# A change to a kernel

A Trainium2 kernel in raw Bass. Each change is traced through the code before it is run; then its result is given, and at the end why.

## The inputs

From the reference program:

~~~python
D_MODEL = 1024
BATCH = 1
SEQ = 256
DEPTH = 2
GRID_W = 64
CTX_LEN = 256
N_MIXERS = 3
NORM_EPS = 1e-6
CHUNK = 64
GLA_HEADS = 4
GLA_KEY = D_MODEL // 2
GLA_VAL = D_MODEL
GLA_DK = GLA_KEY // GLA_HEADS
GLA_DV = GLA_VAL // GLA_HEADS
GLA_RANK = 16
GLA_GATE_NORM = 16.0
GLA_IN = 2 * GLA_KEY + 2 * GLA_VAL + 2 * GLA_RANK
RW_HEAD = 64
RW_HEADS = D_MODEL // RW_HEAD
RW_DECAY_LORA = 64
RW_A_LORA = 64
RW_G_LORA = 160
RW_GN_EPS = 64e-5
MB_INNER = 2 * D_MODEL
MB_HEADDIM = 64
MB_HEADS = MB_INNER // MB_HEADDIM
MB_GROUPS = 4
MB_HPG = MB_HEADS // MB_GROUPS
MB_STATE = 128
MB_BC = MB_GROUPS * MB_STATE
MB_CONV_W = 5
MB_CONV_CH = MB_INNER + 2 * MB_BC
MB_IN = 2 * MB_INNER + 2 * MB_BC + 2 * MB_HEADS
D_FF = 2816
N_EXPERTS = 8
TOP_K = 2
D_FF_EXPERT = 3584
N_GLA = len(range(0, DEPTH, N_MIXERS))
N_RWKV = len(range(1, DEPTH, N_MIXERS))
N_MAMBA = len(range(2, DEPTH, N_MIXERS))
N_DENSE = len(range(0, DEPTH, 2))
N_MOE = len(range(1, DEPTH, 2))
~~~

The reference program's inputs, by name, type and shape:

~~~text
x: float32 [1, 256, 1024]
c: float32 [1, 1024]
ctx: float32 [1, 256, 1024]
c_ctx: float32 [1024]
mod_w: float32 [2, 1024, 6144]
mod_b: float32 [2, 6144]
norm_g: float32 [2, 4, 1024]
gla_w_in: float32 [1, 1024, 3104]
gla_w_g2: float32 [1, 2, 16, 512]
gla_b_g: float32 [1, 2, 512]
gla_norm_g: float32 [1, 256]
gla_w_out: float32 [1, 1024, 1024]
rw_mu: float32 [1, 6, 1024]
rw_w_rkv: float32 [1, 3, 1024, 1024]
rw_w_o: float32 [1, 1024, 1024]
rw_w0: float32 [1, 2, 1024]
rw_w1: float32 [1, 2, 1024, 64]
rw_w2: float32 [1, 2, 64, 1024]
rw_a0: float32 [1, 2, 1024]
rw_a1: float32 [1, 2, 1024, 64]
rw_a2: float32 [1, 2, 64, 1024]
rw_g1: float32 [1, 1024, 160]
rw_g2: float32 [1, 160, 1024]
rw_k_k: float32 [1, 1024]
rw_k_a: float32 [1, 1024]
rw_r_k: float32 [1, 16, 64]
rw_ln_g: float32 [1, 1024]
rw_ln_b: float32 [1, 1024]
mb_w_in: float32 [0, 1024, 5184]
mb_conv_w: float32 [0, 5, 3072]
mb_conv_b: float32 [0, 3072]
mb_dt_bias: float32 [0, 2, 32]
mb_a_log: float32 [0, 2, 32]
mb_d: float32 [0, 32]
mb_norm_g: float32 [0, 2048]
mb_w_out: float32 [0, 2048, 1024]
ff_w_gu: float32 [1, 1024, 5632]
ff_w_d: float32 [1, 2816, 1024]
moe_router: float32 [1, 1024, 8]
moe_w_gu: float32 [1, 8, 1024, 7168]
moe_w_d: float32 [1, 8, 3584, 1024]
~~~

## The kernel

This version passes the check below. Parts that the changes do not touch are left out, as marked.

~~~python
import concourse.bass as bass
from concourse import mybir
from contextlib import ExitStack
import numpy as np
F32 = mybir.dt.float32
ALU = mybir.AluOpType
ACT = mybir.ActivationFunctionType
AX = mybir.AxisListType
P = 128
D = 1024
KT = D // P
SEG = 256
TOK = 2 * SEG
CH = 64
NCH = TOK // CH
EPS = 1e-6
GH, GDK, GDV, GRANK = 4, 128, 256, 16
# ... lines 18 to 20 left out
RING = 6
SLOT = 2048
PACKS = [[("mod_b", 96), ("c", 8), ("c_ctx", 8), ("gla_b_g", 8), ("gla_norm_g", 2)],
         [("norm_g", 64), ("rw_mu", 48), ("rw_w0", 16)],
         [("rw_a0", 16), ("rw_k_k", 8), ("rw_k_a", 8), ("rw_r_k", 8), ("rw_ln_g", 8), ("rw_ln_b", 8)]]
VEC = {}
# ... lines 27 to 29 left out
        VEC[_name] = _n * P + _row
        _row += _rows
HP = D // P
SC = SEG // CH
GW = 64
GRK = 160
DECAY = float(np.exp(-0.5))
N_MASKS = 2 * (5 + 6 * 2 * 2)
NE, FE = 8, 3584
# ... lines 39 to 41 left out
GCOLS = 896
# ... lines 43 to 47 left out
def hybrid_backbone(nc, A, out):
    ctx = ExitStack()
    with ctx:
        def sb(name, cols):
            return ctx.enter_context(nc.sbuf_tensor(name, [P, cols], F32))
        def sem(name):
            return ctx.enter_context(nc.semaphore(name))
        X = sb("x_stream", KT * TOK)[:, :].rearrange("p (k t) -> p k t", k=KT)
        ARENA = 32000
        ring_arena = sb("ring_arena", RING * SLOT + ARENA)
        ring, arena = ring_arena[:, 0:RING * SLOT], ring_arena[:, RING * SLOT:]
        vecs = sb("vecs", 3 * P)
# ... lines 60 to 67 left out
        sq = sb("sq", 2 * TOK)
        std = sb("std", TOK)
        rstd = sb("rstd", TOK)
        ntmp = sb("ntmp", 2 * TOK)
        banks = ctx.enter_context(nc.psum_tensor("banks", [P, 8 * 512], F32))
        ps = [banks[:, 512 * i:512 * i + 512] for i in range(8)]
        def at(off, *dims):
            n = 1
            for d in dims:
                n *= d
            assert off + n <= ARENA, (off, n)
            v = arena[:, off:off + n]
            if len(dims) == 2:
                return v.rearrange("p (a b) -> p a b", a=dims[0])
            if len(dims) == 3:
                return v.rearrange("p (a b c) -> p a b c", a=dims[0], b=dims[1])
            return v
# ... lines 85 to 89 left out
        K = at(6144, GH, TOK)
        V = at(8192, 4, GVAL)
        O1 = at(8192, KT, TOK)
        R = at(12288, KT, TOK)
# ... lines 94 to 103 left out
        ST = at(20480, 2, GDV)
        KC = at(29248, GH, TOK)
        QD, KI = [QF, Q], [KF, K]
        csil = [at(31744, KT, 32), at(22528, KT, 32)]
        mod_rows = [ntmp[:, 512 * (r % 2):512 * (r % 2) + 512] if r < 3 else at(21504 + 512 * (r % 2), 512) for r in range(6)]
        H2 = at(0, KT, TOK)
        HID = at(4096, FT, TOK)
        SIL = at(15360, 4, TOK)
        O2 = at(17408, KT, TOK)
        KK, KEY = at(0, SC, HP, CH), at(2048, SC, HP, CH)
        AA = [at(4096 + 2048 * d, SC, HP, CH) for d in range(2)]
# ... lines 115 to 122 stand in the diff
        LW1, LA1, LG1 = at(25088, KT, P), at(26112, KT, P), at(27136, KT, GRK)
        LW2, LA2 = at(28416, D), at(29440, D)
        G1 = at(30464, SEG)
        G2 = masks2[0:GRK - P, 0:SEG]
        LM = [[at(30720 + 64 * (2 * m + q), CH) for q in range(2)] for m in range(6)]
        STRICT = [at(30720 + 64 * (12 + q), CH) for q in range(2)]
# ... lines 129 to 144 stand in the diff
            WORK[d]["e2"] = WORK[d]["sum"]
            WORK[d]["e3"] = X[:, :, CH * (2 + d):CH * (2 + d) + CH]
            WORK[d]["ST"] = X[:, :, CH * d:CH * d + CH]
        U1 = at(4096, SC, HP, CH)
        GW2A, GW2B = at(18432, D), at(19456, D)
        O3 = at(20480, KT, SEG)
# ... lines 151 to 174 left out
        S = {n: sem(n) for n in (
# ... lines 176 to 194 left out
        def second_items(eng, item):
            eng.wait_ge(S["route"], 1)
            with eng.Fori(0, MORE_ITEMS) as x:
                over = eng.value_load(more_i[0:1, bass.ds(x, 1)], min_val=0, max_val=1)
                n = eng.value_load(more_i[0:1, bass.ds(x + MORE_ITEMS, 1)], min_val=NE, max_val=NE + MORE_ITEMS)
                with eng.If(over > 0):
                    item(x, n)
# ... lines 202 to 207 stand in the diff
            return slice(SEG * sg, SEG * sg + SEG)
# ... lines 209 to 214 stand in the diff
        gu_in = [sem(f"gu_in{i}") for i in range(GU_RING)]
        wd_in = [sem(f"wd_in{i}") for i in range(WD_RING)]
        N_SMALL = 2
        def cols256(w, n, width=256):
            v = w.rearrange("(k p) n -> p k n", p=P)
            return [v[:, :, i * 256:i * 256 + width] for i in range(n)]
        chunks, frees, first = [], [], {}
        def stream(name, views, said, start, step):
            first[name] = len(chunks)
            for i, v in enumerate(views):
                chunks.append(v)
                frees.append((S[said], start + step * (i + 1)))
# ... lines 227 to 241 left out
        ffa, ffb = cols256(A["ff_w_gu"][0][:, 0:DFF], 11), cols256(A["ff_w_gu"][0][:, DFF:2 * DFF], 11)
# ... lines 243 to 245 left out
        stream("ff_d", [A["ff_w_d"][0].rearrange("(k p) n -> p k n", p=P)[:, 2 * i:2 * i + 2, :] for i in range(11)], "ffd", 0, 1)
        stream("mod5", mod_rounds(1, 2), "mod_mm", 40, 1)
        rkv = A["rw_w_rkv"][0]
        PJ1 = [49, 49 + 50]
        PROJ_END = [49 + 50, 49 + 50 + 60]
        KEY_PJ = [p + 34 for p in PJ1]
        MIX_DONE = [PJ1[sg] + n for sg, ns in enumerate(((1, 18, 42, 50), (1, 18, 42, 50, 58, 60))) for n in ns]
        for sg in range(2):
            for n, name in ((1, "k"), (2, "v"), (0, "r"))[:2 + sg]:
# ... lines 255 to 270 stand in the diff
            def value(self, lat, i, name):
                n = len(self.steps[lat])
# ... lines 273 to 279 stand in the diff
            return v.rearrange("p (k n) -> p k n", k=k)
        def arrived(eng, cid):
            eng.wait_ge(w_in[cid % RING], 16 * (cid // RING + 1))
        block = ctx.enter_context(nc.Block())
        @block.sync
        def _(sp):
            for n, name in enumerate(("ctx", "x")):
                sp.dma_start(x_tm[:, 2 * n:2 * n + 2, :],
                             A[name][0].rearrange("(t p) d -> p t d", p=P)).then_inc(S["x_in"], 16)
            for n, pack in enumerate(PACKS):
                row = 0
                for name, rows in pack:
                    v = A[name]
# ... lines 293 to 296 left out
                    sp.dma_start(packs[row:row + rows, n, :], v.rearrange("(r c) -> r c", c=P)).then_inc(S["vec_in"], 16)
                    row += rows
            for cid, src in enumerate(chunks):
                if cid >= RING:
                    sp.wait_ge(*frees[cid - RING])
                for lat, name in enumerate(("rw_k1", "rw_o")):
                    if cid == first[name]:
                        for d in range(2):
                            sp.wait_ge(dv_s[d], DVS.before(lat, SC))
                kk, cc = src.shape[1], src.shape[2]
                dst = ring[:, (cid % RING) * SLOT:(cid % RING) * SLOT + kk * cc].rearrange("p (k n) -> p k n", k=kk)
                sp.dma_start(dst, src).then_inc(w_in[cid % RING], 16)
                if cid == RING - 1:
# ... lines 310 to 312 left out
                    for d in range(2):
                        sp.dma_start(W2[16 * d:16 * d + 16, d, :], A["gla_w_g2"][0, d]).then_inc(S["small_in"], 16)
            gu, wd = A["moe_w_gu"][0], A["moe_w_d"][0]
            def expert(e, n):
                for g in range(GROUPS):
                    for half in range(2):
                        col = half * FE + GCOLS * g
                        for kp in range(4):
                            u = 8 * g + 4 * half + kp
                            src = gu[e, 256 * kp:256 * kp + 256, col:col + GCOLS].rearrange("(k p) n -> p k n", p=P)
                            sp.wait_ge(S["gu_used"], GU_UNITS * n + u + 1)
                            sp.dma_start(gu_slots[u % GU_RING].rearrange("p (k n) -> p k n", k=2), src).then_inc(gu_in[u % GU_RING], 16)
                for u in range(WD_UNITS):
                    src = wd[e, SEG * u:SEG * u + SEG, :].rearrange("(k p) n -> p k n", p=P)
# ... lines 327 to 338 left out
        def _(pool):
            g = nc.gpsimd
            n = [0]
            def link(ins):
                n[0] += 1
                ins.then_inc(S["p_chain"], 1)
                pool.wait_ge(S["p_chain"], n[0])
# ... lines 346 to 367 left out
            for q in range(2):
                rows = slice(CH * q, CH * q + CH)
                def select(v, op, base, mult, pattern):
                    g.affine_select(out=v[rows], in_=v[rows], compare_op=op, fill=0.0, base=base,
                                    pattern=pattern, channel_multiplier=mult).then_inc(S["masks1"], 1)
                    count[0] += 1
# ... lines 374 to 380 stand in the diff
                    link(g.memset(HEAD_ONES[CH:P, CH:P], 1.0))
                select(STRICT[0], ALU.is_gt, 0, -1, [[1, CH]])
                select(STRICT[1], ALU.is_gt, 0, 1, [[-1, CH]])
                select(INCL[0], ALU.is_ge, 0, -1, [[1, CH]])
                select(INCL[1], ALU.is_ge, 0, 1, [[-1, CH]])
                select(EYE2, ALU.is_equal, 0, 1, [[-1, CH]])
                for m in range(6):
                    h, b, nb = 2 ** m, 2 ** (m + 1), CH // 2 ** (m + 1)
                    for w in range(2):
                        cols = LM[m][w].rearrange("p (n z) -> p n z", z=b)
                        link(g.memset(cols[rows, :, (0 if w == 0 else h):(h if w == 0 else b)], 0.0))
# ... lines 392 to 395 left out
            for sg in range(2):
                if sg == 1:
                    for d in range(2):
                        pool.wait_ge(pe_s[d], PES.before(0, SC))
                        pool.wait_ge(dv_s[d], DVS.before(0, SC))
                for dst, src in ([(LW1[:, :, CH * d:CH * d + CH], A["rw_w1"][0, d].rearrange("(k p) n -> p k n", p=P)) for d in range(2)]
# ... lines 402 to 405 left out
                    pool.dma_start(dst, src).then_inc(S["rw_small"], 16)
            for d in range(2):
                pool.wait_ge(pe_s[d], all_scanned)
                pool.wait_ge(dv_s[d], DVS.before(1, SC))
            pool.dma_start(GW2A[:, :], A["rw_g2"][0, 0:P, :]).then_inc(S["rw_small"], 16)
            pool.dma_start(GW2B[0:GRK - P, :], A["rw_g2"][0, P:GRK, :]).then_inc(S["rw_small"], 16)
            pool.wait_ge(S["post_done"], 3 * KT)
            pool.dma_start(RT[:, :, :], A["moe_router"][0].rearrange("(k p) n -> p k n", p=P)).then_inc(S["rt_in"], 16)
# ... lines 414 to 427 left out
        def _(pe):
# ... lines 429 to 436 left out
            for n, pack in enumerate(PACKS):
                rows = sum(r for _, r in pack)
# ... lines 439 to 453 left out
            def mod_select(r, bank):
                pe.wait_ge(S["mod_copy"], r + 1)
                pick = ident[:, :].rearrange("p (j b) -> p j b", b=32)[:, :, 0:2]
# ... lines 457 to 533 left out
            pe.wait_ge(S["pj_out"], tile[0])
# ... lines 535 to 623 left out
            def mix(sg):
                pe.wait_ge(S["mix_ready"], jn[0] + 1)
# ... lines 626 to 632 left out
            def segment(sg):
                norm_stats(4 + sg, SEG)
                pe.wait_ge(S["rw_small"], 16 * 7 * (sg + 1))
                for w1, w2, hid in ((LW1, LW2, WL), (LA1, LA2, AL)):
                    hidden(w1, P, mix(sg))
                    pe.wait_ge(S["pj_out"], tile[0])
# ... lines 639 to 642 left out
                project(first[f"rw_k{sg}"], mix(sg), SEG, 4)
                for p in range(HP):
# ... lines 645 to 647 left out
                    T.matmul(ps[6 + p % 2][:, 0:SEG], HEAD_ONES[:, :], sq[:, (p % 2) * TOK:(p % 2) * TOK + SEG],
                             start=True, stop=True).then_inc(S["kn_mm"], 1)
                project(first[f"rw_v{sg}"], mix(sg), SEG, 4)
                if sg:
                    project(first["rw_r1"], mix(sg), SEG, 4)
                    src = mix(sg)
                    hidden(LG1[:, :, 0:P], P, src)
                    hidden(LG1[:, :, P:GRK], GRK - P, src)
# ... lines 656 to 712 stand in the diff
                    pe.wait_ge(S["st_zero"], 2)
                for i in range(SC):
                    scan(sg, i)
            for d in range(2):
                pe.wait_ge(dv_s[d], DVS.before(1, SC))
            for p in range(HP):
# ... lines 719 to 721 left out
                T.matmul(by_chunk(ps[p % 2]), HEAD_ONES[:, :], U1[:, :, p, :], start=True, stop=True).then_inc(S["b_mm"], 1)
            for p in range(HP):
                if p >= 2:
                    pe.wait_ge(S["mean_sub"], p - 1)
                T.matmul(by_chunk(ps[2 + p % 2]), HEAD_ONES[:, :], YY[:, :, p, :], start=True, stop=True).then_inc(S["mean_mm"], 1)
# ... lines 727 to 749 left out
            pe.wait_ge(S["pj_out"], tile[0])
# ... lines 751 to 785 left out
            def item(n):
# ... lines 787 to 795 left out
                for g in range(GROUPS):
                    for half in range(2):
                        pe.wait_ge(S["sil" if half == 0 else "hh"], 2 * GROUPS * n + 2 * g)
                        for kp in range(4):
# ... lines 800 to 804 left out
                            for c, kk in [(c, kk) for c in range(GT_N) for kk in range(2)]:
                                bank = ps[2 * half + c // 4]
                                for h in range(2):
                                    ins = T.matmul(bank[CH * h:CH * h + CH, (c % 4) * CAP:(c % 4) * CAP + CAP],
                                                   w[:, kk, c * P + CH * h:c * P + CH * h + CH], XG[:, 2 * kp + kk, :],
                                                   start=(kp == 0 and kk == 0 and c % 4 == 0), stop=(kp == 3 and kk == 1),
                                                   skip_group_check=True)
# ... lines 812 to 842 left out
        def _(act):
            C = nc.scalar
            n_link = [0]
            def link(ins):
                n_link[0] += 1
                ins.then_inc(S["s_chain"], 1)
                act.wait_ge(S["s_chain"], n_link[0])
# ... lines 850 to 856 left out
            def modulate(m, dst, layer, sub, segs):
                for k in range(KT):
                    act.wait_ge(S["nt_ready"], KT * m + k + 1)
                    for q, sg in enumerate(segs):
                        ins = C.activation(dst[:, k, q * SEG:(q + 1) * SEG],
                                           ntmp[:, (k % 2) * TOK + q * SEG:(k % 2) * TOK + (q + 1) * SEG], ACT.Identity,
                                           scale=pre_gain(layer, sub, k, sg), bias=mod(layer, 3 * sub, k, sg))
# ... lines 864 to 876 left out
            def empty(dst, func=ACT.Copy, rows=P, width=TOK, **kw):
# ... lines 878 to 880 left out
                src = ps[n % 6][0:rows, 0:width]
                if len(dst.shape) == 3:
                    src = src.rearrange("p (c t) -> p c t", c=SC)
# ... lines 884 to 889 left out
            def prep(d, between):
# ... lines 891 to 893 left out
                for h in range(GH):
                    col = VEC["gla_b_g"] + GH * d + h
                    empty(LA[:, h, :], ACT.Identity, bias=vecs[:, col:col + 1])
                act.wait_ge(S["pj_out"], tile[0])
# ... lines 898 to 934 left out
            act.wait_ge(S["pj_out"], tile[0])
# ... lines 936 to 939 left out
            for p in range(FT // 2):
                for j in range(2):
# ... lines 942 to 945 left out
                    C.activation(SIL[:, n % 4, :], ps[4 * (p % 2) + j][:, :], ACT.Silu).then_inc(S["ff_sil"], 1)
            act.wait_ge(S["ffd"], FT // 2)
            for k in range(KT):
                C.copy(O2[:, k, :], ps[k][:, :]).then_inc(S["ffd_out"], 1)
# ... lines 950 to 953 left out
            def norm_root(sg, p):
                act.wait_ge(S["kn_max"], HP * sg + p + 1)
                q = slice((p % 2) * TOK, (p % 2) * TOK + SEG)
                C.activation(ntmp[:, q], ntmp[:, q], ACT.Sqrt).then_inc(S["kn_sqrt"], 1)
            def segment(sg):
# ... lines 959 to 961 left out
                for hid, func, base, dst in ((WL, ACT.Tanh, "rw_w0", SG), (AL, ACT.Copy, "rw_a0", AA)):
                    empty(hid[:, :], func, width=SEG)
                    for d in range(2):
                        for p in range(HP):
                            col = VEC[base] + HP * d + p
                            empty(pairs(dst[d], p), ACT.Sigmoid, width=SEG, bias=vecs[:, col:col + 1])
                for p in range(HP):
# ... lines 969 to 972 left out
                    col = VEC["rw_k_k"] + p
                    C.activation(sq[:, (p % 2) * TOK:(p % 2) * TOK + SEG], ps[n % 6][:, 0:SEG], ACT.Square,
                                 scale=vecs[:, col:col + 1]).then_inc(S["k_sq"], 1)
                    empty(pairs(KEY, p), width=SEG)
# ... lines 977 to 980 left out
                for p in range(HP):
                    empty(pairs(VT, p), width=SEG)
                if sg:
                    for p in range(HP):
                        empty(pairs(RR, p), width=SEG)
                    empty(G1[:, :], ACT.Sigmoid, width=SEG)
# ... lines 987 to 1028 stand in the diff
                    act.wait_ge(dv_s[d], DVS.before(sg, SC))
            for p in range(HP):
                act.wait_ge(S["mean_sub"], p + 1)
                if p >= 2:
                    act.wait_ge(S["var_mm"], p - 1)
                C.activation(sq[:, (p % 2) * TOK:(p % 2) * TOK + SEG], pairs(YY, p), ACT.Square).then_inc(S["var_sq"], 1)
# ... lines 1035 to 1037 left out
                C.activation(std[:, 0:SEG], ps[4 + p % 2][:, 0:SEG], ACT.Sqrt, scale=1.0 / CH, bias=64e-5).then_inc(S["var_std"], 1)
            for k in range(KT):
                empty(O3[:, k, :], width=SEG)
            act.wait_ge(S["pj_out"], tile[0])
# ... lines 1042 to 1045 left out
            for n in range(4):
                act.wait_ge(S["h_tm"], n + 1)
                C.copy(HTM[:, n // 2, 512 * (n % 2):512 * (n % 2) + 512], ps[n][:, :]).then_inc(S["h_tm_out"], 1)
            act.wait_ge(S["ex_in"], 1)
            C.activation(EXL[:, :, :], EXL[:, :, :], ACT.Exp).then_inc(S["ex_out"], 1)
            def item(n):
                for q in range(2):
                    act.wait_ge(S["xg"], 2 * n + q + 1)
                    C.copy(XG[:, 4 * q:4 * q + 4, :], ps[4 + q][:, 0:4 * CAP].rearrange("p (a b) -> p a b", a=4))                        .then_inc(S["xg_out"], 1)
                for g in range(GROUPS):
                    act.wait_ge(S["gu_used"], GU_RING + GU_UNITS * n + 8 * g + 4)
                    act.wait_ge(S["hh"], 2 * GROUPS * n + 2 * g)
                    C.activation(SX[:, 0:4, :], ps[0][:, 0:4 * CAP].rearrange("p (a b) -> p a b", a=4), ACT.Silu).then_inc(S["sil"], 1)
                    C.activation(SX[:, 4:7, :], ps[1][:, 0:3 * CAP].rearrange("p (a b) -> p a b", a=3), ACT.Silu).then_inc(S["sil"], 1)
                act.wait_ge(S["pwt"], n + 1)
                C.copy(PWT[0:CAP, :], ps[4][0:CAP, 0:SEG]).then_inc(S["pwt_out"], 1)
                act.wait_ge(S["wd_used"], WD_RING + WD_UNITS * (n + 1))
                for h in range(2):
                    C.copy(YS[0:CAP, 512 * h:512 * h + 512], ps[6 + h][0:CAP, :]).then_inc(S["yd_out"], 1)
# ... lines 1065 to 1069 left out
            for n in range(4):
                act.wait_ge(S["out_t"], n + 1)
                C.copy(OT[:, n // 2, 512 * (n % 2):512 * (n % 2) + 512], ps[n][:, :]).then_inc(S["out_c"], 1)
        @block.vector
        def _(dve):
            Vv = nc.vector
            n_link = [0]
            def link(ins):
                n_link[0] += 1
                ins.then_inc(S["v_chain"], 1)
                dve.wait_ge(S["v_chain"], n_link[0])
# ... lines 1081 to 1126 left out
            for n in range(3):
                rows = sum(r for _, r in PACKS[n])
# ... lines 1129 to 1259 left out
            def segment(sg):
                normalise(4 + sg, 2 + sg, X[:, :, tok_cols(sg)], SEG)
                dve.wait_ge(S["h_ready"], KT * (3 + sg))
                shift(sg)
                for j in (1, 4, 2, 3, 0, 5)[:4 + 2 * sg]:
                    n = jn[0]
                    jn[0] += 1
                    if n >= 2:
                        dve.wait_ge(S["pj"], MIX_DONE[n - 2])
                    for k in range(KT):
                        col = VEC["rw_mu"] + KT * j + k
                        ins = Vv.scalar_tensor_tensor(XJ[n % 2][:, k, :], XX[:, k, :], vecs[:, col:col + 1], HS[:, k, :],
                                                      ALU.mult, ALU.add)
# ... lines 1273 to 1278 stand in the diff
                for p in range(HP + 1):
                    if p < HP:
                        q = slice((p % 2) * TOK, (p % 2) * TOK + SEG)
                        dve.wait_ge(S["kn_mm"], HP * sg + p + 1)
                        if p >= 2:
                            dve.wait_ge(S["kn_rcp"], HP * sg + p - 1)
                        Vv.tensor_scalar(ntmp[:, q], ps[6 + p % 2][:, 0:SEG], 1e-24, None, ALU.max).then_inc(S["kn_max"], 1)
                    if p >= 1:
# ... lines 1287 to 1290 left out
                        Vv.reciprocal(rstd[:, 0:SEG], ntmp[:, q]).then_inc(S["kn_rcp"], 1)
                        dve.wait_ge(S["kn_rcp"], HP * sg + o + 1)
                        dve.wait_ge(S["pj_out"], KEY_PJ[sg] + o + 1)
                        col = VEC["rw_k_k"] + o
# ... lines 1295 to 1297 left out
            def pick(v, d, g):
                return v[:, g % SC if d == 0 else SC - 1 - g % SC, :, :]
            def sums(g):
                for d in range(2):
                    w = WORK[d]
                    sg_c = pick(SG[d], d, g).rearrange("p a b -> p (a b)")
                    run = w["sum"].rearrange("p a b -> p (a b)")
                    if d == 1:
                        sg_c, run = sg_c[:, ::-1], run[:, ::-1]
                    Vv.tensor_tensor_scan(run, chunk_reset[:, :], sg_c, 0.0, ALU.mult, ALU.add).then_inc(pre_v[d], 1)
                for d in range(2):
                    w = WORK[d]
                    dve.wait_ge(pre_v[d], 3 * g + 1)
                    Vv.tensor_tensor(w[f"A{g % 2}"], w["sum"], pick(SG[d], d, g), ALU.subtract).then_inc(pre_v[d], 1)
            def removal(g):
                for d in range(2):
                    dve.wait_ge(pre_s[d], 3 * g + 1)
                    e1 = WORK[d][f"A{g % 2}"]
# ... lines 1316 to 1325 stand in the diff
                    for c, n in what:
                        dve.wait_ge(c.sems[d], c.value(lat, i, n))
                    dve.wait_ge(dv_s[d], DVS.before(lat, i) + said[d])
                def said_one(d):
                    said[d] += 1
                said = [0, 0]
                def mult(d, dst, a, b, *what):
                    need(d, *what)
                    Vv.tensor_tensor(dst, a, b, ALU.mult).then_inc(dv_s[d], 1)
                    said_one(d)
                def add(d, dst, a, b, *what):
# ... lines 1337 to 1389 stand in the diff
                if sg == 0:
# ... lines 1391 to 1414 stand in the diff
            for p in range(HP):
                dve.wait_ge(S["b_mm"], p + 1)
                Vv.tensor_tensor(VT[:, :, p, :], VT[:, :, p, :], bank3(p % 2), ALU.mult).then_inc(S["b_out"], 1)
            for p in range(HP):
                dve.wait_ge(S["mean_mm"], p + 1)
                Vv.scalar_tensor_tensor(YY[:, :, p, :], bank3(2 + p % 2), -1.0 / CH, YY[:, :, p, :],
                                        ALU.mult, ALU.add).then_inc(S["mean_sub"], 1)
            for p in range(HP):
                y = YY[:, :, p, :]
                dve.wait_ge(S["var_std"], p + 1)
                link(Vv.reciprocal(rstd[:, 0:SEG], std[:, 0:SEG]))
                Vv.tensor_tensor(y, y, rstd[:, 0:SEG].rearrange("p (c t) -> p c t", c=SC), ALU.mult).then_inc(S["yn"], 1)
# ... lines 1427 to 1515 left out
~~~

## The check

Each version is built for the chip and then run in the instruction-level simulator with its race detector on. The run must end, and the outputs must be finite and agree with the reference within bounds. A version can fail by a data race, a semaphore race, a deadlock, NaN or inf, wrong values, a read of memory that it has not written, or a refusal by the build. The simulator fills memory that was never written with NaN and refuses most reads of bytes that still belong to an earlier tile.

## Change 1, to the kernel above

~~~diff
--- before.py
+++ after.py
@@ -115,8 +115,10 @@
         SG = [at(8192 + 2048 * d, SC, HP, CH) for d in range(2)]
         VT = at(12288, SC, HP, CH)
         RR = at(14336, SC, HP, CH)
-        YY = at(16384, SC, HP, CH)
+        YY = at(22528, SC, HP, CH)
         XX = at(16384, KT, SEG)
+        KD = [at(16384, SC, HP, CH), KEY]
+        KD_TMP = at(18432, SC, HP, CH)
         HS = at(18432, KT, SEG)
         XJ = [at(20480 + 2048 * n, KT, SEG) for n in range(2)]
         WL, AL = at(24576, SEG), at(24832, SEG)
@@ -129,16 +131,14 @@
         INCL = [at(30720 + 64 * (14 + q), CH) for q in range(2)]
         EYE2 = at(30720 + 64 * 16, CH)
         HEAD_ONES = at(31808, P)
-        PC = [at(31936 + 8 * d, HP) for d in range(2)]
-        KAM = at(31952, HP)
+        PC = [[at(31936 + 8 * (2 * q + d), HP) for d in range(2)] for q in range(2)]
+        KAM = at(31968, HP)
         def by_pair(v):
             return v.rearrange("p (a b) -> p a b", a=HP)
-        scan_tiles = [by_pair(arena[:, 18432 + 512 * n:18432 + 512 * n + 512]) for n in range(22)]
+        scan_tiles = [by_pair(arena[:, 18432 + 512 * n:18432 + 512 * n + 512]) for n in range(22) if not 8 <= n < 12]
         scan_tiles += [by_pair(ring[:, 512 * n:512 * n + 512]) for n in range(RING * SLOT // 512)]
-        scan_tiles += [by_pair(v[:, 512 * n:512 * n + 512]) for v in (sq, ntmp) for n in range(2)]
         WORK = []
-        SCAN_NAMES = ("B", "K", "T", "TT", "X", "A0", "A1", "R", "Bt", "Kt", "Vt", "Lak", "Mrb", "Mrk", "W", "SA",
-                      "NT1", "NT2", "NT3", "NT4", "NT5", "t", "kka")
+        SCAN_NAMES = ("B", "K", "T", "TT", "X", "A0", "A1", "R0", "R1", "Bt", "Kt", "Vt", "Lak", "Mrb", "Mrk", "W", "SA", "NT")
         for d in range(2):
             WORK.append(dict(zip(SCAN_NAMES, scan_tiles[d::2])))
             WORK[d]["sum"] = by_pair((std, rstd)[d][:, :])
@@ -202,6 +202,11 @@
             return eng.value_load(more_i[0:1, 2 * MORE_ITEMS:2 * MORE_ITEMS + 1], min_val=NE, max_val=NE + MORE_ITEMS)
         def two_banks(b):
             return banks[:, 512 * b:512 * b + 1024].rearrange("p (a b) -> p a b", a=HP)
+        def scan_bank(d, pair, half):
+            v = banks[:, 512 * (4 * d + 2 * pair):512 * (4 * d + 2 * pair) + 1024]
+            return v.rearrange("p (g s a b) -> p g s a b", g=2, s=2, a=4)[:, :, half]
+        def by_bank(v):
+            return v.rearrange("p (g a) b -> p g a b", g=2)
         def by_chunk(bank):
             return bank[:, 0:SEG].rearrange("p (c t) -> p c t", c=SC)
         def tok_cols(sg):
@@ -209,6 +214,7 @@
         pe_s = [sem(f"scan_pe{d}") for d in range(2)]
         dv_s = [sem(f"scan_dve{d}") for d in range(2)]
         ac_s = [sem(f"scan_act{d}") for d in range(2)]
+        fr_s = [sem(f"scan_front{d}") for d in range(2)]
         pre_v = [sem(f"pre_dve{d}") for d in range(2)]
         pre_s = [sem(f"pre_act{d}") for d in range(2)]
         w_in = [sem(f"w_in{i}") for i in range(RING)]
@@ -255,16 +261,15 @@
                 stream(f"rw_{name}{sg}", cols256(rkv[n], 4), "pj", PJ1[sg] + 34 + 8 * "kvr".index(name), 2)
         stream("rw_o", cols256(A["rw_w_o"][0], 4), "pj", PROJ_END[1], 2)
         levels = range(1, 6)
-        PE_STEPS, DV_STEPS, AC_STEPS = [], [], []
+        PE_STEPS, DV_STEPS, AC_STEPS, FR_STEPS = [], [], [], []
         for lat in range(2):
-            PE_STEPS.append(["Vt", "NT", "Lak"] + ["Mrb", "Mrk"] * lat + ["Bt", "Kt", "T0"]
-                            + [x for l in levels for x in [f"X{l}"] + [f"TX{l}"] * (l < 5) + [f"TXT{l}"]]
-                            + ["W", "SA"] + ["y"] * lat + ["U"])
-            DV_STEPS.append(["kka", "B"] + ["R"] * lat + ["PC", "t1", "t2", "t3", "K", "TT0", "TT", "NT1", "Lak"]
-                            + ["Mrb", "Mrk"] * lat
-                            + ["NT2", "NT3", "NT4", "NT5"] + [x for l in levels for x in [f"T{l}"] * (l < 5) + [f"TT{l}"]]
-                            + ["y"] * lat + ["U", "ST"])
-            AC_STEPS.append(["Vt", "Bt", "Kt", "T0"] + [f"X{l}" for l in levels] + ["W", "SA"])
+            PE_STEPS.append(["NT", "Vt", "N", "Lak"] + ["Mrb", "Mrk"] * lat + ["Bt", "TT0", "X1", "TX1", "Kt"]
+                            + [x for l in range(1, 4) for x in (f"TT{l}", f"X{l + 1}", f"TX{l + 1}")]
+                            + ["TT4", "X5", "TXT5", "W", "SA"] + ["y"] * lat + ["U"])
+            DV_STEPS.append(["-N", "Lak", "T0"] + ["Mrb", "Mrk"] * lat
+                            + [x for l in range(1, 5) for x in (f"X{l}", f"T{l}")] + ["X5", "TT5"] + ["y"] * lat + ["U", "ST"])
+            AC_STEPS.append(["NT", "Vt", "TT0", "Bt"] + ["Kt"] + ["TT1", "TT2", "TT3", "TT4", "W", "SA"])
+            FR_STEPS.append(["B", "K"] + ["R"] * lat + ["PC"])
         class Steps:
             def __init__(self, steps, sems):
                 self.steps, self.sems = steps, sems
@@ -273,7 +278,7 @@
                 return SC * len(self.steps[0]) * lat + i * n + self.steps[lat].index(name) + 1
             def before(self, lat, i):
                 return SC * len(self.steps[0]) * lat + i * len(self.steps[lat])
-        PES, DVS, ACS = Steps(PE_STEPS, pe_s), Steps(DV_STEPS, dv_s), Steps(AC_STEPS, ac_s)
+        PES, DVS, ACS, FRS = Steps(PE_STEPS, pe_s), Steps(DV_STEPS, dv_s), Steps(AC_STEPS, ac_s), Steps(FR_STEPS, fr_s)
         all_scanned = SC * (len(PE_STEPS[0]) + len(PE_STEPS[1]))
         def slot(cid, k):
             v = ring[:, (cid % RING) * SLOT:(cid % RING + 1) * SLOT]
@@ -374,7 +379,9 @@
                     pool.wait_ge(S["masks1"], count[0])
                 if q == 0:
                     count = [0]
-                    for v in [x for m in LM for x in m] + STRICT + INCL + [EYE2]:
+                    for v in [x for m in LM for x in m]:
+                        link(g.memset(v, -1.0))
+                    for v in STRICT + INCL + [EYE2]:
                         link(g.memset(v, 1.0))
                     link(g.memset(HEAD_ONES[:, :], 0.0))
                     link(g.memset(HEAD_ONES[0:CH, 0:CH], 1.0))
@@ -656,57 +663,90 @@
                 pe.wait_ge(S["pj_out"], tile[0])
                 pe.wait_ge(S["kn_done"], HP * (sg + 1))
             def scan(lat, i):
-                bank = [ps[4 * d:4 * d + 4] for d in range(2)]
+                w = WORK
+                both = range(2)
                 rows = [slice(0, CH), slice(CH, P)]
-                both = range(2)
-                w = WORK
-                def heads(d, b, terms, need):
+                def wait_for(d, need):
                     for c, n in need:
                         pe.wait_ge(c.sems[d], c.value(lat, i, n))
+                def head(d, pair, half, p, lhs, rhs, home, start, stop):
+                    bank = ps[4 * d + 2 * pair + p // 4]
+                    col = 256 * half + CH * (p % 4)
+                    for r in range(2):
+                        o = r if home or p < 4 else 1 - r
+                        ins = T.matmul(bank[rows[o], col:col + CH], lhs[rows[r], p, :],
+                                       EYE2[rows[r], :] if rhs is None else rhs[rows[r], p, :],
+                                       start=start, stop=stop, skip_group_check=True)
+                    return ins
+                def swapped(d, pair, half, terms, need):
+                    wait_for(d, need)
+                    for p in range(4):
+                        for q, (lhs, rhs) in enumerate(terms):
+                            for g in range(2):
+                                ins = head(d, pair, half, p + 4 * g, lhs, rhs, False, p == 0 and q == 0, q == len(terms) - 1)
+                    ins.then_inc(pe_s[d], 1)
+                def home(d, pair, half, lhs, rhs, need):
+                    wait_for(d, need)
                     for p in range(HP):
-                        for q, (lhs, rhs) in enumerate(terms):
-                            for r in rows:
-                                ins = T.matmul(bank[d][b][r, p * CH:p * CH + CH], lhs[r, p, :],
-                                               EYE2[r, :] if rhs is None else rhs[r, p, :],
-                                               start=(q == 0), stop=(q == len(terms) - 1))
+                        ins = head(d, pair, half, p, lhs, rhs, True, p % 4 == 0, True)
+                    ins.then_inc(pe_s[d], 1)
+                def home_and_swapped(d, pair, half, first, terms, need):
+                    wait_for(d, need)
+                    chain = [first] + terms
+                    for p in range(4, HP):
+                        head(d, pair, half, p, *first, True, p == 4, False)
+                    for q in range(len(terms)):
+                        for p in range(4):
+                            head(d, pair, half, p, *chain[q], True, p == 0 and q == 0, False)
+                            head(d, pair, half, p + 4, *terms[q], False, False, q == len(terms) - 1)
+                    for p in range(4):
+                        ins = head(d, pair, half, p, *chain[-1], True, False, True)
                     ins.then_inc(pe_s[d], 1)
                 A = [w[d][f"A{i % 2}"] for d in both]
+                R = [w[d][f"R{i % 2}"] for d in both]
+                done = [DVS.before(lat, i) for d in both]
                 for d in both:
-                    heads(d, 3, [(VT[:, i if d == 0 else SC - 1 - i], None)], [])
+                    pe.wait_ge(pre_v[d], 3 * (SC * lat + i) + 3)
+                    if lat and i:
+                        pe.wait_ge(dv_s[d], done[d] - 2)
+                    swapped(d, 0, 0, [(w[d]["B"], A[d])], [(FRS, "B")])
+                    swapped(d, 0, 1, [(VT[:, i if d == 0 else SC - 1 - i], None)], [])
                 for d in both:
-                    heads(d, 0, [(w[d]["B"], A[d])], [(DVS, "B")])
-                    heads(d, 1, [(w[d]["K"], A[d])], [(DVS, "K")])
+                    if i:
+                        pe.wait_ge(dv_s[d], done[d] - 1)
+                    swapped(d, 1, 0, [(A[d], w[d]["B"])], [])
+                    swapped(d, 1, 1, [(w[d]["K"], A[d])], [(FRS, "K")])
                 if lat:
                     for d in both:
-                        heads(d, 2, [(w[d]["B"], w[d]["R"])], [])
-                        heads(d, 3, [(w[d]["K"], w[d]["R"])], [(ACS, "Vt")])
+                        swapped(d, 0, 0, [(w[d]["B"], R[d])], [(ACS, "Vt"), (FRS, "R")])
+                        swapped(d, 0, 1, [(w[d]["K"], R[d])], [])
                 for d in both:
-                    heads(d, 1, [(w[d]["B"], None)], [(DVS, "Lak")])
-                    heads(d, 2, [(w[d]["K"], None)], [(DVS, "Mrb")] if lat else [])
+                    swapped(d, 1, 1, [(w[d]["B"], None)], [(DVS, "Lak")])
                 for d in both:
-                    heads(d, 3, [(w[d]["TT"], None)], [(DVS, "Mrk")] if lat else [(DVS, "TT"), (ACS, "Vt")])
-                for l in levels:
+                    swapped(d, 1, 0, [(w[d]["T"], None)], [(DVS, "T0")])
+                for d in both:
+                    swapped(d, 0, 0, [(w[d]["NT"], w[d]["T"])], [(DVS, "Mrk")] if lat else [(ACS, "Vt")])
+                for l in range(1, 5):
                     for d in both:
-                        if l == 1:
-                            heads(d, 0, [(w[d]["NT1"], w[d]["T"])], [(DVS, "NT5"), (ACS, "T0")])
-                        else:
-                            heads(d, 0, [(w[d][f"NT{l}"], w[d]["T"])], [(DVS, f"T{l - 1}")])
+                        swapped(d, 1, 0, [(w[d]["TT"], w[d]["X"])], [(DVS, f"X{l}"), (ACS, "Bt" if l == 1 else f"TT{l - 1}")])
+                    if l == 1:
+                        for d in both:
+                            swapped(d, 0, 1, [(w[d]["K"], None)], [])
                     for d in both:
-                        if l < 5:
-                            heads(d, 1, [(w[d]["TT"], w[d]["X"])], [(ACS, f"X{l}")] + ([(DVS, f"TT{l - 1}")] if l > 1 else []))
-                            heads(d, 2, [(w[d]["X"], w[d]["TT"])], [])
-                        else:
-                            heads(d, 2, [(w[d]["X"], w[d]["TT"])], [(ACS, "X5"), (DVS, "TT4")])
+                        swapped(d, 1, 1, [(w[d]["T"], None)], [(DVS, f"T{l}")])
+                        swapped(d, 0, 0, [(w[d]["NT"], w[d]["T"])], [(ACS, "Kt")])
                 for d in both:
-                    pe.wait_ge(dv_s[d], DVS.before(lat, i))
-                    heads(d, 3, [(A[d], w[d]["ST"]), (w[d]["Lak"], w[d]["Vt"])], [])
+                    home(d, 1, 0, w[d]["X"], w[d]["TT"], [(DVS, "X5"), (ACS, "TT4")])
                 for d in both:
-                    heads(d, 0, [(w[d]["TT"], w[d]["W"])], [(ACS, "W"), (DVS, "TT5")])
+                    pe.wait_ge(dv_s[d], done[d])
+                    home_and_swapped(d, 0, 0, (A[d], w[d]["ST"]), [(w[d]["Lak"], w[d]["Vt"])], [])
+                for d in both:
+                    swapped(d, 1, 0, [(w[d]["TT"], w[d]["W"])], [(ACS, "W"), (DVS, "TT5")])
                 for d in both:
                     if lat:
-                        heads(d, 1, [(w[d]["ST"], w[d]["R"]), (w[d]["SA"], w[d]["Mrb"]), (w[d]["Vt"], w[d]["Mrk"])],
-                              [(ACS, "SA")])
-                    heads(d, 2, [(w[d]["Bt"], w[d]["SA"]), (w[d]["Kt"], w[d]["Vt"])], [(ACS, "SA")])
+                        home_and_swapped(d, 0, 0, (w[d]["ST"], R[d]), [(w[d]["SA"], w[d]["Mrb"]), (w[d]["Vt"], w[d]["Mrk"])],
+                                         [(ACS, "SA")])
+                    swapped(d, 1, 0, [(w[d]["Bt"], w[d]["SA"]), (w[d]["Kt"], w[d]["Vt"])], [(ACS, "SA")])
             for sg in range(2):
                 segment(sg)
                 if sg == 0:
@@ -987,42 +1027,45 @@
                     empty(G2, ACT.Sigmoid, rows=GRK - P, width=SEG)
                 act.wait_ge(S["pj_out"], tile[0])
                 act.wait_ge(S["kn_done"], HP * (sg + 1))
-            def before_scan(g):
-                for d in range(2):
-                    w = WORK[d]
-                    act.wait_ge(pre_v[d], 3 * g + 2)
-                    e1 = w[f"A{g % 2}"]
-                    C.activation(e1, e1, ACT.Exp, scale=-DECAY).then_inc(pre_s[d], 1)
-                    C.activation(w["e3"], w["sum"], ACT.Exp, scale=DECAY).then_inc(pre_s[d], 1)
-                    act.wait_ge(pre_s[d], 3 * g + 2)
-                    C.activation(w["e2"], w["sum"], ACT.Exp, scale=-DECAY).then_inc(pre_s[d], 1)
+            def exp1(d, g):
+                act.wait_ge(pre_v[d], 3 * g + 2)
+                e1 = WORK[d][f"A{g % 2}"]
+                C.activation(e1, e1, ACT.Exp, scale=-DECAY).then_inc(pre_s[d], 1)
+            def exp3(d, g):
+                if g:
+                    act.wait_ge(fr_s[d], FRS.before(g // SC, g % SC))
+                C.activation(WORK[d]["e3"], WORK[d]["sum"], ACT.Exp, scale=DECAY).then_inc(pre_s[d], 1)
+            def exp2(d, g):
+                act.wait_ge(pre_s[d], 3 * g + 2)
+                C.activation(WORK[d]["e2"], WORK[d]["sum"], ACT.Exp, scale=-DECAY).then_inc(pre_s[d], 1)
             def scan(lat, i):
-                def step(d, dst, src, func, scale, need):
+                def step(d, dst, src, scale, need):
                     for c, n in need:
                         act.wait_ge(c.sems[d], c.value(lat, i, n))
-                    C.activation(dst, src, func, scale=scale).then_inc(ac_s[d], 1)
-                def bk(d, b):
-                    return ps[4 * d + b][:, :].rearrange("p (a b) -> p a b", a=HP)
+                    C.activation(by_bank(dst), src, ACT.Copy, scale=scale).then_inc(ac_s[d], 1)
                 w = WORK
                 for d in range(2):
-                    step(d, w[d]["Vt"], bk(d, 3), ACT.Copy, 1.0, [(PES, "Vt")])
+                    step(d, w[d]["NT"], scan_bank(d, 0, 0), 1.0, [(PES, "Vt")])
+                    step(d, w[d]["Vt"], scan_bank(d, 0, 1), 1.0, [])
                 for d in range(2):
-                    step(d, w[d]["Bt"], bk(d, 1), ACT.Copy, 1.0, [(PES, "Bt")])
-                    step(d, w[d]["Kt"], bk(d, 2), ACT.Copy, 1.0, [(PES, "Kt")])
+                    step(d, w[d]["TT"], scan_bank(d, 1, 0), 1.0, [(PES, "TT0")])
+                    step(d, w[d]["Bt"], scan_bank(d, 1, 1), 1.0, [])
                 for d in range(2):
-                    step(d, w[d]["T"], bk(d, 3), ACT.Copy, 1.0, [(PES, "T0")])
-                for l in levels:
+                    step(d, w[d]["Kt"], scan_bank(d, 0, 1), 1.0, [(PES, "Kt")])
+                for l in range(1, 5):
                     for d in range(2):
-                        step(d, w[d]["X"], bk(d, 0), ACT.Copy, -1.0, [(PES, f"X{l}")])
-                    if l == 3 and i < SC - 1:
-                        before_scan(SC * lat + i + 1)
+                        step(d, w[d]["TT"], scan_bank(d, 1, 1), 1.0, [(PES, f"TT{l}")])
+                        if l > 1 and i < SC - 1:
+                            (exp1, exp3, exp2)[l - 2](d, SC * lat + i + 1)
                 for d in range(2):
-                    step(d, w[d]["W"], bk(d, 3), ACT.Copy, -1.0, [(PES, "W")])
+                    step(d, w[d]["W"], scan_bank(d, 0, 0), -1.0, [(PES, "W")])
                 for d in range(2):
-                    step(d, w[d]["SA"], bk(d, 0), ACT.Copy, 1.0, [(PES, "SA")])
+                    step(d, w[d]["SA"], scan_bank(d, 1, 0), 1.0, [(PES, "SA")])
             for sg in range(2):
                 segment(sg)
-                before_scan(SC * sg)
+                for exp in (exp1, exp3, exp2):
+                    for d in range(2):
+                        exp(d, SC * sg)
                 for i in range(SC):
                     scan(sg, i)
                 for d in range(2):
@@ -1273,6 +1316,20 @@
                     ins.then_inc(S["mix_ready"], 1)
                     if j == 3:
                         keys(sg)
+                directions(sg)
+            def directions(sg):
+                def flat(v):
+                    return v[:, :, :, :].rearrange("p c a b -> p (c a b)")
+                dve.wait_ge(S["pj_out"], KEY_PJ[sg] + HP)
+                for dst, a in ((KD[0], AA[0]), (KD_TMP, AA[1])):
+                    for p in range(HP):
+                        k = VEC["rw_k_a"] + p
+                        ins = Vv.tensor_scalar(dst[:, :, p, :], a[:, :, p, :], vecs[:, k:k + 1], KAM[:, p:p + 1], ALU.mult, ALU.add)
+                link(ins)
+                Vv.tensor_tensor(flat(KD[0]), flat(KD[0]), flat(KEY), ALU.mult)
+                link(Vv.tensor_tensor(flat(AA[0]), flat(AA[0]), flat(KK), ALU.mult))
+                Vv.tensor_tensor(flat(KEY), flat(KEY), flat(KD_TMP), ALU.mult)
+                link(Vv.tensor_tensor(flat(AA[1]), flat(AA[1]), flat(KK), ALU.mult))
             def keys(sg):
                 if sg == 0:
                     link(Vv.tensor_scalar(KAM[:, :], vecs[:, VEC["rw_k_a"]:VEC["rw_k_a"] + HP], -1.0, 1.0, ALU.mult, ALU.add))
@@ -1316,10 +1373,8 @@
                     Vv.tensor_tensor(e1, pick(KK, d, g), e1, ALU.mult).then_inc(pre_v[d], 1)
             def scan(lat, i):
                 w = WORK
-                def bk(d, b):
-                    return ps[4 * d + b][:, :].rearrange("p (a b) -> p a b", a=HP)
                 def over(v):
-                    return v.unsqueeze(1).to_broadcast([P, HP, CH])
+                    return v.unsqueeze(1).unsqueeze(1).to_broadcast([P, 2, 4, CH])
                 def vec(v):
                     return v.unsqueeze(2).to_broadcast([P, HP, CH])
                 def need(d, *what):
@@ -1337,53 +1392,47 @@
                     need(d, *what)
                     Vv.tensor_tensor(dst, a, b, ALU.add).then_inc(dv_s[d], 1)
                     said_one(d)
-                ka = vecs[:, VEC["rw_k_a"]:VEC["rw_k_a"] + HP]
                 for d in range(2):
-                    dve.wait_ge(pe_s[d], PES.before(lat, i))
-                for d in range(2):
-                    dve.wait_ge(pre_v[d], 3 * (SC * lat + i) + 3)
-                    mult(d, w[d]["kka"], pick(KK, d, i), pick(AA[d], d, i))
-                    dve.wait_ge(pre_s[d], 3 * (SC * lat + i) + 3)
-                    mult(d, w[d]["B"], w[d]["kka"], w[d]["e3"])
-                    if lat:
-                        mult(d, w[d]["R"], pick(RR, d, i), w[d]["e2"])
-                    need(d)
-                    Vv.tensor_copy(PC[d], w[d]["e2"][:, :, CH - 1 if d == 0 else 0]).then_inc(dv_s[d], 1)
-                    said_one(d)
-                for d in range(2):
-                    mult(d, w[d]["t"], pick(AA[d], d, i), vec(ka))
-                    add(d, w[d]["t"], w[d]["t"], vec(KAM))
-                    mult(d, w[d]["t"], w[d]["t"], pick(KEY, d, i))
-                    mult(d, w[d]["K"], w[d]["t"], w[d]["e3"])
-                for d in range(2):
-                    mult(d, w[d]["TT"], bk(d, 0), over(LM[0][d]), (PES, "NT"))
-                    need(d)
-                    Vv.tensor_tensor(w[d]["TT"], over(EYE2), w[d]["TT"], ALU.subtract).then_inc(dv_s[d], 1)
-                    said_one(d)
-                    mult(d, w[d]["NT1"], bk(d, 0), over(LM[1][d]))
-                    mult(d, w[d]["Lak"], bk(d, 1), over(STRICT[d]), (PES, "Lak"))
+                    t = by_bank(w[d]["T"])
+                    mult(d, t, scan_bank(d, 1, 0), over(LM[0][1 - d]), (PES, "Lak"))
+                    mult(d, by_bank(w[d]["Lak"]), scan_bank(d, 1, 1), over(STRICT[d]))
+                    add(d, t, t, over(EYE2))
                 if lat:
                     for d in range(2):
-                        mult(d, w[d]["Mrb"], bk(d, 2), over(INCL[d]), (PES, "Mrb"))
-                        mult(d, w[d]["Mrk"], bk(d, 3), over(INCL[d]), (PES, "Mrk"))
-                for l in levels:
-                    if l == 1:
-                        for n in range(2, 6):
-                            for d in range(2):
-                                mult(d, w[d][f"NT{n}"], bk(d, 0), over(LM[n][d]))
+                        mult(d, by_bank(w[d]["Mrb"]), scan_bank(d, 0, 0), over(INCL[d]), (PES, "Mrk"))
+                        mult(d, by_bank(w[d]["Mrk"]), scan_bank(d, 0, 1), over(INCL[d]))
+                g = SC * lat + i + 1
+                for l in range(1, 6):
                     for d in range(2):
-                        if l < 5:
-                            add(d, w[d]["T"], w[d]["T"], bk(d, 1), (PES, f"TX{l}"))
-                        add(d, w[d]["TT"], w[d]["TT"], bk(d, 2), (PES, f"TXT{l}"))
-                    if l == 2 and i < SC - 1:
-                        sums(SC * lat + i + 1)
+                        mult(d, by_bank(w[d]["X"]), scan_bank(d, 0, 0), over(LM[l][1 - d]), (PES, f"X{l}"))
+                    for d in range(2):
+                        t = by_bank(w[d]["T" if l < 5 else "TT"])
+                        add(d, t, t, scan_bank(d, 1, 0), (PES, f"TX{l}" if l < 5 else "TXT5"))
+                    if l == 1 and i < SC - 1:
+                        sums(g)
                     if l == 3 and i < SC - 1:
-                        removal(SC * lat + i + 1)
+                        removal(g)
+                if i < SC - 1:
+                    front(g)
                 for d in range(2):
                     if lat:
-                        add(d, pick(YY, d, i), pick(YY, d, i), bk(d, 1), (PES, "y"))
-                    add(d, w[d]["ST"], w[d]["ST"], bk(d, 2), (PES, "U"))
-                    mult(d, w[d]["ST"], w[d]["ST"], vec(PC[d]), (DVS, "U"))
+                        y = by_bank(pick(YY, d, i))
+                        add(d, y, y, scan_bank(d, 0, 0), (PES, "y"))
+                    st = by_bank(w[d]["ST"])
+                    add(d, st, st, scan_bank(d, 1, 0), (PES, "U"))
+                    mult(d, w[d]["ST"], w[d]["ST"], vec(PC[i % 2][d]), (DVS, "U"))
+            def front(g):
+                lat, i = g // SC, g % SC
+                for d in range(2):
+                    w = WORK[d]
+                    dve.wait_ge(pre_s[d], 3 * g + 3)
+                    if i:
+                        dve.wait_ge(pe_s[d], PES.value(lat, i - 1, "Kt"))
+                    Vv.tensor_tensor(w["B"], pick(AA[d], d, g), w["e3"], ALU.mult).then_inc(fr_s[d], 1)
+                    Vv.tensor_tensor(w["K"], pick(KD[d], d, g), w["e3"], ALU.mult).then_inc(fr_s[d], 1)
+                    if lat:
+                        Vv.tensor_tensor(w[f"R{i % 2}"], pick(RR, d, g), w["e2"], ALU.mult).then_inc(fr_s[d], 1)
+                    Vv.tensor_copy(PC[i % 2][d], w["e2"][:, :, CH - 1 if d == 0 else 0]).then_inc(fr_s[d], 1)
             for sg in range(2):
                 segment(sg)
                 dve.wait_ge(S["mix_ready"], 4 + 6 * sg)
@@ -1391,24 +1440,22 @@
                     for d in range(2):
                         Vv.memset(WORK[d]["ST"], 0.0).then_inc(S["st_zero"], 1)
                     dve.wait_ge(S["st_zero"], 2)
-                else:
-                    link(Vv.memset(YY[:, :, :, :], 0.0))
                 dve.wait_ge(S["pj_out"], PROJ_END[sg])
                 dve.wait_ge(S["kn_done"], HP * (sg + 1))
                 sums(SC * sg)
                 removal(SC * sg)
+                front(SC * sg)
+                if sg:
+                    link(Vv.memset(YY[:, :, :, :], 0.0))
                 for i in range(SC):
                     scan(sg, i)
             for d in range(2):
                 dve.wait_ge(dv_s[d], DVS.before(1, SC))
-            link(Vv.scalar_tensor_tensor(U1[:, :, :, :].rearrange("p c a b -> p (c a b)"),
-                                         AA[0][:, :, :, :].rearrange("p c a b -> p (c a b)"), -2.0,
-                                         AA[1][:, :, :, :].rearrange("p c a b -> p (c a b)"), ALU.add, ALU.add))
+            link(Vv.tensor_tensor(U1[:, :, :, :].rearrange("p c a b -> p (c a b)"),
+                                  KD[0][:, :, :, :].rearrange("p c a b -> p (c a b)"),
+                                  KD[1][:, :, :, :].rearrange("p c a b -> p (c a b)"), ALU.add))
             for p in range(HP):
-                u, k = U1[:, :, p, :], VEC["rw_k_a"] + p
-                link(Vv.tensor_scalar(u, u, vecs[:, k:k + 1], 2.0, ALU.mult, ALU.add))
-                link(Vv.tensor_tensor(u, u, KEY[:, :, p, :], ALU.mult))
-                k = VEC["rw_r_k"] + p
+                u, k = U1[:, :, p, :], VEC["rw_r_k"] + p
                 Vv.scalar_tensor_tensor(u, u, vecs[:, k:k + 1], RR[:, :, p, :], ALU.mult, ALU.mult).then_inc(S["u_ready"], 1)
             def bank3(b):
                 return ps[b][:, 0:SEG].rearrange("p (c t) -> p c t", c=SC)
~~~

### Trace

1. The diff, hunk by hunk.
 - YY moves to 22528; KD and KD_TMP are new (16384, KEY, 18432).
 - PC gains a parity index and KAM moves to 31968. Scan tiles 8..11, sq and ntmp leave the tile list, and the name list shrinks to 18.
 - `scan_bank`, `by_bank` and the semaphores `fr_s` are new. Step lists are rewritten and `FRS` is added.
 - Pool sets the LM masks to -1.0.
 - PE scan: new helpers `swapped`, `home`, `home_and_swapped`, with two halves per bank pair.
 - ACT: exps are split, and evacuations change.
 - DVE: `directions` and `front` are new, scan is rewritten, the YY memset moves, and U1 comes from KD.

2. Layout. YY is 4*8*64 = 2048 words, 22528..24576. Tiles n=8..11 cover exactly that range and are filtered out. O3 ends at 22528. XJ[1] is the same range; the memset follows `dve.wait_ge(S["pj_out"], PROJ_END[sg])`, after the last mix product is evacuated. Tiles: 18 in the arena + 24 in the ring = 42, 21 per direction, and 18 are named. PC ends at 31936+24+8 = 31968, where KAM starts; KAM ends at 31976 of 32000. Later MoE buffers over 22528 are in left-out lines and are not judged.

3. `directions`. Does it read AA, KEY or KK early? It waits for pj_out at KEY_PJ+8. Before that come 1+16+1+16 = 34 evacuations, then 8 keys, so AA and KEY are written. KK comes from `keys`, earlier on DVE's strict FIFO. The skill's VectorE page warns that same-engine read-after-write needs a semaphore; `link(ins)` waits on a later instruction before KK and KD are read. KD[0] lies over XX and KD_TMP over HS, whose mixes were issued earlier on DVE. The unlinked product into KD[0] is followed by `link(... AA[0] ...)`. KEY is rewritten only after KD[0] has used it. The new U1 is key*(a0*ka+1-ka) + key*(a1*ka+1-ka), equal to the old form.

4. Step lists against issue order. PE per d, lat 1: NT, Vt, N, Lak, Mrb, Mrk, Bt, TT0, X1, TX1, Kt, TT1, X2, TX2, TT2, X3, TX3, TT3, X4, TX4, TT4, X5, TXT5, W, SA, y, U. The loops issue exactly this. DVE: -N, Lak, T0, Mrb, Mrk, X1, T1 .. X4, T4, X5, TT5, y, U, ST: equal. ACT: NT, Vt, TT0, Bt, Kt, TT1..TT4, W, SA: equal. Front: B, K, (R), PC: equal. Before the final entries, `done-2` is y and `done-1` is U.

5. Do the halves cause bank conflicts? Pair 0 is banks 4d and 4d+1; pair 1 is 4d+2 and 4d+3.
 - NT/Vt on pair 0 are read by ACT; Mrb waits ACS Vt. N/Lak on pair 1 are read by DVE; Bt waits DVE Lak.
 - X1 waits Mrk (or ACS Vt). TX1 waits DVE X1 and ACS Bt, so pair 1 is free; Kt is issued after that same X1 wait. TT1 waits T1. X2 waits ACS Kt.
 - Middle trip l=3: TX3 waits X3 and TT2, TT3 waits T3, X4 uses pair 0 already freed by X3.
 - Last: TXT5 waits X5 and TT4; W follows X5; SA waits ACS W and TT5; y and U wait ACS SA.
 - Next i: NT waits y when lat=1 (for lat=0 the last pair-0 read, W, was already awaited); N waits U.
 ACT and DVE never read one pair together: each changeover passes through a PE step that waited for the other reader.

6. Does the row swap mix heads? For p>=4 `swapped` writes to the other half. B, A, K, ST, R are home; NT, T, Lak, Mrb, Mrk, Bt, Kt, Vt come out swapped. X = NT,T (both swapped) goes home; TT from T goes home. TX from home TT,X comes out swapped, matching T. TXT5 uses `home` on home operands, matching TT. W joins A,ST (home) with Lak,Vt (swapped) and lands home. SA is swapped. y and U land home, matching YY and ST. Every add agrees.

7. Different row tiles of one tiling mode that write one bank and quadrant at the same time collide, by the skill's PSUM page. In `swapped`, bank g always maps row tile r to the same output half. In `home_and_swapped`, bank+1 first takes home p=4..7, then swapped p=4. Could p=7, r=1 (bottom) overlap swapped p=4, r=0 (bottom)? Between them lies p=0 home r=1, on the very array tile of p=7, r=1; matmuls start in order, so it queues behind that one and swapped p=4 behind it. The tail runs on bank 0 only, in home mapping. Other mapping changes follow waits: X5/TT4 before `home`, ACS W before SA.

8. Accumulation bits. In `swapped`, `p == 0 and q == 0` clears each bank and quadrant once; p=1..3 find clear bits, overwrite, then q=1 adds. Clearing the other half's bits leaves its data, and that half is finished. `home_and_swapped` clears at p==4 and p==0, q==0; for W the p+4 term adds to set bits. For y, p<4 takes first, t0, t1 and p>=4 takes first, t0, t1. Complete.

9. Algebra. LM is now -1, fills remain 0. w=0 keeps later columns (upper), w=1 the transpose. N is the transpose of NT, so `LM[..][1 - d]` fits. T0 = I - masked N. X = -mask(N T); T is block diagonal with exact zeros, so the unmasked NT contributes nothing wrong in the kept block. Could NT overflow? The exponent is at most 0.6065*64 = 39, about 7e16: finite. T += T X, then TT += (T X)^T at level 5: the old recurrence.

10. Prefetch. At i=0: DVE l=1 runs sums(1); ACT after TT2 runs exp1(1), needing pre_v 5; removal(1) at l=3 waits pre_s 4; exp3 waits FRS.before(0,1)=3, from front(0); exp2 follows TT4; front(1) waits pre_s 6 and PE Kt of scan 0. TT4 needs only T4, so no cycle. exp3 of g=0 lacks its own pre_v wait, but exp1 of the same d ran first on ACT. At g=4 exp3 waits 12, all of sg 0's front steps. Last trip i=3 has no prefetch on either engine.
 Overwrites: B has its last reader at Bt and K at Kt, the later of the two, awaited. R and A alternate, and their old readers (y, W of i-1) precede U, awaited by DVE. `sum` is overwritten after front's e2 reads on DVE. PC parity keeps PC(i) until ST. GW2A and sg 1's LW loads wait dv_s, which follows all front work.

11. Operands. `scan_bank` gives [P,2,4,64], three free dims; `over`, `by_bank` of ST (strides 2048, 512, 1) and YY match. Each DVE instruction takes at most one PSUM input and all engines write fp32. Tensor inputs start at partition 0.

12. YY adds: chunk 2 is touched by d=1 at i=1 and d=0 at i=2, with dv_s[1] waits between them; the memset is linked. No fault was found. The riskiest access is the mixed row-tile accumulation in bank+1, closed by the interleaved `head(d, pair, half, p, *chain[q], True, ...)`. The remaining doubt is YY's new range against left-out later buffers. The forecast is a pass.

Verdict before the run: it passes the check (chance of passing: 83 in 100).

### Result

The version failed with a data race.

~~~text
PsumBankConflict: PSUM bank conflict (core 0): PE WRITE(banks) and the earlier PE WRITE(banks) both use PSUM bank 1, partitions 64-95, and nothing orders them: the earlier instruction is PE instruction #2291 and engine PE is only synchronized with PE instructions through #2251. PSUM collision: two Tensor Engine matmuls from different row tiles (stationary operands at SBUF partitions 64 and 0, tiling mode 64x64) write the same PSUM bank quadrant (partitions 64-127 and 64-127) without ordering. The PE array runs different row tiles of one tiling mode concurrently; on trn2 this is NRT error 1004 (PSUM_COLLISION) at 4 or more fp32 columns per matmul and silently wrong sums at 1-2 columns.
Prior Instruction I-4200 :  PE Matmult out=[dt.float32@banks_set+262848:[[4096, 64], [1, 64]]] in=[dt.float32@x_stream_set+265728:[[4096, 64], [1, 64]], dt.float32@ring_arena_set+2872768:[[44288, 64], [1, 64]]] start_tensor_calc=False stop_tensor_calc=False tile_size=(64, 64) tile_position=(64, 64) 
Current Instruction I-4203 :  PE Matmult out=[dt.float32@banks_set+262656:[[4096, 64], [1, 64]]] in=[dt.float32@ring_arena_set+2304:[[44288, 64], [1, 64]], dt.float32@ring_arena_set+3328:[[44288, 64], [1, 64]]] start_tensor_calc=False stop_tensor_calc=True tile_size=(64, 64) tile_position=(0, 64) 
~~~

## Trying a fix

Both writes are one `W` call for d=0. Prior I-4200 (tile (64, 64), offset 262848 = 64*4096 + 512 + 192) is the home matmul of p=7, r=1: `A0` with `ST` into bank 1, partitions 64-127. Current I-4203 (tile (0, 64), offset 262656) is the swapped p=4, r=0: `Lak` with `Vt` into the same partitions. Only p=0 lies between. Step 7 examined this pair but took issue order for ordering; the Trainium skill's PSUM page demands synchronisation between different row tiles. `home_and_swapped` set it off, and its `y` call repeats it. A repair can make PE wait for the last home matmul of p 4..7 before the first swapped one. One wait inside the helper serves both calls; elsewhere, changes of mapping already follow waits that cover the older writes.

~~~diff
--- before.py
+++ after.py
@@ -266,5 +266,5 @@
             PE_STEPS.append(["NT", "Vt", "N", "Lak"] + ["Mrb", "Mrk"] * lat + ["Bt", "TT0", "X1", "TX1", "Kt"]
                             + [x for l in range(1, 4) for x in (f"TT{l}", f"X{l + 1}", f"TX{l + 1}")]
-                            + ["TT4", "X5", "TXT5", "W", "SA"] + ["y"] * lat + ["U"])
+                            + ["TT4", "X5", "TXT5", "W_home", "W", "SA"] + ["y_home", "y"] * lat + ["U"])
             DV_STEPS.append(["-N", "Lak", "T0"] + ["Mrb", "Mrk"] * lat
                             + [x for l in range(1, 5) for x in (f"X{l}", f"T{l}")] + ["X5", "TT5"] + ["y"] * lat + ["U", "ST"])
@@ -691,9 +691,11 @@
                         ins = head(d, pair, half, p, lhs, rhs, True, p % 4 == 0, True)
                     ins.then_inc(pe_s[d], 1)
-                def home_and_swapped(d, pair, half, first, terms, need):
+                def home_and_swapped(d, pair, half, first, terms, need, name):
                     wait_for(d, need)
                     chain = [first] + terms
                     for p in range(4, HP):
-                        head(d, pair, half, p, *first, True, p == 4, False)
+                        ins = head(d, pair, half, p, *first, True, p == 4, False)
+                    ins.then_inc(pe_s[d], 1)
+                    wait_for(d, [(PES, name)])
                     for q in range(len(terms)):
                         for p in range(4):
@@ -740,5 +742,5 @@
                 for d in both:
                     pe.wait_ge(dv_s[d], done[d])
-                    home_and_swapped(d, 0, 0, (A[d], w[d]["ST"]), [(w[d]["Lak"], w[d]["Vt"])], [])
+                    home_and_swapped(d, 0, 0, (A[d], w[d]["ST"]), [(w[d]["Lak"], w[d]["Vt"])], [], "W_home")
                 for d in both:
                     swapped(d, 1, 0, [(w[d]["TT"], w[d]["W"])], [(ACS, "W"), (DVS, "TT5")])
@@ -746,5 +748,5 @@
                     if lat:
                         home_and_swapped(d, 0, 0, (w[d]["ST"], R[d]), [(w[d]["SA"], w[d]["Mrb"]), (w[d]["Vt"], w[d]["Mrk"])],
-                                         [(ACS, "SA")])
+                                         [(ACS, "SA")], "y_home")
                     swapped(d, 1, 0, [(w[d]["Bt"], w[d]["SA"]), (w[d]["Kt"], w[d]["Vt"])], [(ACS, "SA")])
             for sg in range(2):
~~~

The wait counts the increment on p=7, r=1, so every home matmul of the second bank has landed before a swapped one starts, in `W` and in `y`. The new steps stand in `PE_STEPS` in issue order, so `PES.value`, `PES.before` and `all_scanned` follow. PE waits only for work it has already issued, so no deadlock arises. The remaining risks are a literal count in a left-out line and a later buffer over the new `YY`; a pass is likely. Chance of passing: 78 in 100.

The patched version failed with a data race.

~~~text
RaceCondition: Single-core race (core 0)
WRITE(ring_arena) without proper synchronization with prior op READ(ring_arena) which is DVE instruction #597, but this WRITE is only synchronized with DVE instructions through #583.
Prior Instruction I-17062 : DVE TensorScalarPtr out=[dt.float32@ring_arena_set+35840:[[44288, 128], [1, 256]]] in=[dt.float32@ring_arena_set+29696:[[44288, 128], [1, 256]], dt.float32@vecs_set+236:[[384, 128], [1, 1]], dt.float32@ring_arena_set+31744:[[44288, 128], [1, 256]]] op0=AluOpType.mult reverse0=False op1=AluOpType.add reverse1=False apply_transpose=False is_tensor_scalar_addr=False is_scalar_tensor_tensor=True is_tensor_tensor_scan=False negate_second_output=False 
[cut]
~~~

### A second try, on top of the first

The first fault is gone; a second one that it hid shows. The message is cut before the line of the write. Prior I-17062, DVE #597, is a mix of `segment(1)`: `vecs` column 236 = 192 + 8*5 + 4, so j=5, k=4; less 12288 its inputs are 17408 (`XX`) and 19456 (`HS`). `directions` follows and writes `KD[0]` over `XX` and `KD_TMP` over `HS`; its first products are very likely the write, since #583 fits the last reciprocal that `keys` waits for. In segment 0 `keys` runs after the last mix, j=3; in segment 1 j=0 and j=5 follow it, and `KEY_PJ` covers neither. DVE must wait for those mixes first. Their last instruction raises `mix_ready`, to 4 or 10; that wait serves both overlays.

~~~diff
--- before.py
+++ after.py
@@ -1323,4 +1323,5 @@
                 def flat(v):
                     return v[:, :, :, :].rearrange("p c a b -> p (c a b)")
+                dve.wait_ge(S["mix_ready"], 4 + 6 * sg)
                 dve.wait_ge(S["pj_out"], KEY_PJ[sg] + HP)
                 for dst, a in ((KD[0], AA[0]), (KD_TMP, AA[1])):
~~~

`4 + 6 * sg` is the count that DVE already waits for after `segment(sg)`, so it is reached, and all mixes are issued before `directions`; no deadlock arises. Every read of `XX` and `HS` then ends before the overlays are written, and the later links cover the rest of `directions`. Segment 1's scan with `R`, `y` and the new `YY` has not yet run, and left-out later buffers over `YY` stay a risk. A pass is likelier than not. Chance of passing: 77 in 100.

The patched version passed the check.

The second run shows the first race gone, and the last confirms both waits together; the `mix_ready` wait was not tested alone, and the patched version was not run on a chip. The waits cure both reported races. The first wait also holds bank 0's home heads 0..3 behind the home heads of 4..7, an order that they do not need. That `#583` is a reciprocal in `keys` is a guess at left-out lines. The line of the second write is cut from the message, so that it stands in `directions` is inferred; the last run agrees with it.

## Why change 1 failed

Two row tiles of one tiling mode must not write one bank and quadrant unordered: the message and the Trainium skill's PSUM page say so. Before the change, `heads` kept each row tile on its own output half.

The second rule is the race detector's: a compute write over bytes that an earlier instruction reads needs a wait or an explicit drain covering that read, even when both run on the Vector engine. Before the change `XX` was overlaid by `YY`, whose memset followed the `mix_ready` wait.

The first hazard is a chip rule (error 1004, or silently wrong sums). Whether this pair overlaps there is not settled: a matmul on I-4200's own tile lies between them, and no run on a chip is shown. Whether a chip would let the second write overtake the read is not settled here either.

The trace in hindsight. Step 7 went wrong. It found the exact pair, then closed it with "matmuls start in order, so it queues behind that one", which infers write separation from array-tile queueing. The same step accepted other mapping changes because waits preceded them; this one had none. Step 12 repeated the closure by calling the interleaving the protection.

Step 3 failed too, as the second run bears out: "issued earlier on DVE" is not completion. It checked that evacuations precede `directions`, but not that in segment 1 two mixes follow `keys`. The patched version passes with a wait at each of the two places.

To carry over. When a change lets matmuls from different row tiles of one tiling mode write one PSUM bank and quadrant, look for a semaphore wait or an explicit drain that covers the older writes at each point where the row-to-output mapping flips. Do not accept issue order or an intervening matmul on the same array tile as that order. When a new buffer overlays an old one, find the wait or explicit drain that covers the old one's last reads and writes, on the same compute engine too and in every trip.
